# A change to a kernel

A Trainium2 kernel in raw Bass. Each change is traced through the code before it is run; then its result is given, and at the end why.

## The inputs

From the reference program:

~~~python
D_MODEL = 1024
BATCH = 1
SEQ = 256
DEPTH = 2
HEAD_DIM = 64
N_HEADS = D_MODEL // HEAD_DIM
N_HEADS_A = N_HEADS // 4
N_HEADS_B = N_HEADS // 4
N_HEADS_C = N_HEADS - N_HEADS_A - N_HEADS_B
WIDTH_A = N_HEADS_A * HEAD_DIM
WIDTH_B = N_HEADS_B * HEAD_DIM
WIDTH_C = N_HEADS_C * HEAD_DIM
DIFF_DIM = HEAD_DIM // 2
ROPE_THETA = 500000.0
ROPE_FRACTION = 4
Q_BLOCK = 128
MOBA_BLOCK = 256
MOBA_TOPK = 3
MOBA_Q_CHUNK = 32
DILATED_PATTERNS = ((128, 1), (512, 4), (2048, 16))
SW_BLOCK = 128
D_FF = ((8 * D_MODEL // 3 + 255) // 256) * 256
CONV_WIDTH = 3
EPS = 1e-6
NEG_INF = -1e30
DEPTH_2 = 1
SSM_WIDTH = D_MODEL // 2
SSM_GROUP = 16
SSM_GROUPS = SSM_WIDTH // SSM_GROUP
SSM_STATE = 64
DT_MIN = 1e-3
DT_MAX = 1e-1
ATTN_HEADS = 8
ATTN_KV_HEADS = 2
ATTN_WIDTH = ATTN_HEADS * HEAD_DIM
IDX_HEADS = 8
IDX_DIM = 32
TOPK_MAX = 256
ROPE_THETA_2 = 10000.0
NEG_BIG = -1e30
PEER_HEADS = 8
PEER_KEYS = 128
PEER_EXPERTS = PEER_KEYS * PEER_KEYS
PEER_KEY_DIM = 128
PEER_TOPK = 16
def setup_inputs(seed=0):
    out = dict(first_inputs(seed))
    for name, value in second_inputs(seed + 1).items():
        if name != "x":
            out[name + "_2"] = value
    return out
def setup_inputs(seed=0):
    import zlib
    import numpy as np
    out = dict(_drawn_inputs(seed))
    spreads = {}
    factors = {'a_re_2': 200.0,
     'norm_f_g_2': 22.961,
     'a_im_2': 32.4,
     'log_dt_2': 34.992,
     'b_re_2': 35.432,
     'b_im_2': 35.992,
     'c_re_2': 38.952,
     'c_im_2': 38.976}
    for name, (base, spread) in spreads.items():
        noise = np.random.default_rng([zlib.crc32(name.encode()), seed]).standard_normal(out[name].shape)
        drawn = base * np.exp(spread * noise) if base else spread * noise
        out[name] = __import__('jax').numpy.asarray(drawn.astype(out[name].dtype))
    for name, factor in factors.items():
        out[name] = (out[name] * factor).astype(out[name].dtype)
    return out
~~~

## The kernel

This version passes the check below. Parts that the changes do not touch are left out, as marked.

~~~python
import math
from contextlib import ExitStack
import numpy as np
import concourse.bass as bass
from concourse import mybir
F32 = mybir.dt.float32
F32R = mybir.dt.float32r
I32 = mybir.dt.int32
U32 = mybir.dt.uint32
BF16 = mybir.dt.bfloat16
ALU = mybir.AluOpType
ACTF = mybir.ActivationFunctionType
# ... lines 13 to 25 left out
K_ID, K_IOTA, K_MC, K_MD, K_CA, K_SA, K_CI, K_SI, K_INV, K_T = 0, 128, 256, 768, 1280, 1344, 1408, 1440, 1472, 1484
# ... lines 27 to 38 left out
    def up(self, *events):
        self.n += self.step
        for ev in events:
            self.values[ev] = self.n
        return self.sem
class Engine:
    def __init__(self, e, counting):
        self.e, self.counting, self.met = e, counting, {}
    def wait_ge(self, signal, *events):
        if not events:
            value = signal.n
        elif self.counting:
            value = 0
        else:
            value = max(signal.values[ev] for ev in events)
        if value > self.met.get(signal.name, 0):
            self.met[signal.name] = value
            self.e.wait_ge(signal.sem, value)
class Count:
    def then_inc(self, sem, n):
        return self
# ... lines 60 to 68 left out
def program(nc, x_d, pos_d, consts_d, smalls_d, win_d, wout_d, wup_d, wdown_d, rows_d, wu_d, wqkv_d, wqk_d, wga_d, wsm_d,
            wglu_d, wsu_d, wau_d, wout2_d, wpq_d, keys_d, ut_d, vt_d, out_d, spill_d):
    with ExitStack() as ctx:
# ... lines 72 to 75 left out
        ids = scoped(ctx, "ids", 128)
# ... lines 77 to 79 left out
        hw, sel_s = scoped(ctx, "hw", 2304), scoped(ctx, "sel_s", 2304)
# ... lines 81 to 85 left out
        con_s = scoped(early, "con", 1664)
# ... lines 87 to 105 left out
        proj = scoped(sc_2, "proj", 2128)[:, :].rearrange("p (t n) -> p t n", t=2)
# ... lines 107 to 109 left out
        BT = scoped(sc_2, "BT", 1024)[:, :].rearrange("p (j i s) -> p j i s", j=2, i=4)
        cw = scoped(sc_2, "cw", 1024)[:, :]
        gy = scoped(sc_2, "gy", 1024)[:, :].rearrange("p (i t) -> p i t", i=4)
# ... lines 113 to 121 left out
        banks = [ctx.enter_context(nc.psum_tensor(f"bank{i}", [128, 512], F32)) for i in range(8)]
        def signal(name, step=1):
            return Signal(ctx.enter_context(nc.semaphore(name)), name, step)
        pe_out, act_out, dve_out, pool_out = [signal(n) for n in ("pe_out", "act_out", "dve_out", "pool_out")]
# ... lines 126 to 131 left out
        plan, first = [], {}
# ... lines 133 to 138 left out
        for L in range(DEPTH):
            stage(("row", "n", L), [(rows_d[L], 1024, False)])
            stage(("win", L), sum([quarters(win_d[L, n]) for n in range(6)], []))
# ... lines 142 to 144 left out
            stage(("wdown", L), [(wdown_d[L, f], 1024, True) for f in range(NTILE)])
# ... lines 146 to 166 left out
        held, halves_of, before, halved = [], [], {}, {}
# ... lines 168 to 181 left out
        normed = [first["wup", L] for L in range(DEPTH)] + [first["win", 1], first["wpq"]]
        lower = []
        for i in range(n_units):
            if i < 6:
                lower.append("pd"[i % 2])
            elif first["ut"] <= i < first["ut"] + J_GATE:
# ... lines 188 to 194 stand in the diff
            elif i >= first["ut"]:
                lower.append("dp"[i % 2])
            elif i >= first["wpq"]:
                lower.append("dp"[i % 2])
            elif i in (first["wout2"] + 5, first["wout2"] + 7):
                lower.append("d")
            elif i >= first["wglu"]:
                lower.append("p")
            else:
                L = 0 if i < first["row", "n", 1] else 1
                if first["row", "n", L] + 7 <= i < first["wdown", L] - 5 and not (L == 0 and i < first["win", 0] + 6):
                    lower.append("ddp"[i % 3])
                elif first["wdown", L] <= i < first["wdown", L] + 6:
                    lower.append("p")
                elif first["wdown", L] + 6 <= i < first["wdown", L] + NTILE:
# ... lines 210 to 238 left out
        def con(c, n):
            return con_s[:, c - 128:c - 128 + n]
# ... lines 241 to 247 left out
        iota = con(K_IOTA, 128)
        maskC = con(K_MC, 512).rearrange("p (t k) -> p t k", t=2)
        maskD = con(K_MD, 512).rearrange("p (t k) -> p t k", t=2)
# ... lines 251 to 261 left out
        dt_, xr, th, rr, fr = [stat(16) for _ in range(5)]
        sn, cn, sh, e1, kr, ki = [stat(16) for _ in range(6)]
        t16 = [stat(16) for _ in range(4)]
        lam = [stat(1) for _ in range(DEPTH)]
# ... lines 266 to 268 left out
        rlam = [stat(4) for _ in range(2)]
# ... lines 270 to 316 left out
        def pair_of(maps, c):
            return [i for i in (c, c + 1) if 0 <= i < len(maps) and maps[i]]
# ... lines 319 to 322 left out
        att2 = tab_s[:, 0:3072]
        kk_s, ki_s = tab_s[:, 4096:4608], tab_s[:, 4608:4864]
        rel = [sel_s[:, 0:1024].rearrange("p (h s) -> p h s", h=8), tab_s[:, 0:2048].rearrange("p (h s) -> p h s", h=8)]
        sc = [sel_s[:, 1024 + 256 * t:1280 + 256 * t] for t in range(2)]
        mask2 = [sel_s[:, 1536 + 256 * t:1792 + 256 * t] for t in range(2)]
        ya = tab_s[:, 3072:4096].rearrange("p (t n) -> p t n", t=2)
        ropeQ_tmp = [gates[:, 0, 1024:1664], gates[:, 1, 1024:1664], tab_s[:, 0:640], tab_s[:, 4096:4736]]
# ... lines 330 to 339 stand in the diff
        Br = [ssb[:, 1024 + 512 * j:1536 + 512 * j].rearrange("p (n c) -> p n c", n=16) for j in range(2)]
        tmpb = ssb[:, 2048:2560].rearrange("p (n c) -> p n c", n=16)
        Cr, nCi = cw[:, 0:512], cw[:, 512:1024]
        nCr = gy[:, 2:4, :].rearrange("p i t -> p (i t)")
        prod, *turned_z = [a.rearrange("p (a b t) -> p a b t", a=2, b=2) for a in (ssb[:, 0:1024], ssb[:, 1024:2048], ssv[:, 512:1536])]
# ... lines 345 to 348 left out
        srcs2 = [proj[:, :, 128 * j:128 * j + 128] for j in range(4)]
        srcs2 += [kk_s.rearrange("p (t c) -> p t c", t=2)[:, :, 128 * j:128 * j + 128] for j in range(2)]
        srcs2 += [proj[:, :, 768 + 128 * j:896 + 128 * j] for j in range(2)]
        srcs2 += [ki_s.rearrange("p (t c) -> p t c", t=2)]
        maps2 = []
        for t in range(2):
            for h in range(8):
                o = 64 * (h % 2)
                maps2.append((t + 1, qT2[o:o + 64, h // 2, tcols(t)], qT2[o:o + 64, 4 + h // 4, 0:128 * t + 128],
                              [proj[:, k, 640 + 64 * (h // 4):704 + 64 * (h // 4)] for k in range(2)],
# ... lines 359 to 368 left out
        S = RT(4096).rearrange("p (t n c) -> p t n c", t=2, n=16)
# ... lines 370 to 378 left out
        sel = RT(256).rearrange("p (a n) -> p a n", a=2)
# ... lines 380 to 393 left out
        bank_of = {}
        def ps(*item):
            return banks[bank_of[item]][:, :]
# ... lines 397 to 409 left out
        def sp(q):
            q.e.dma_start(x[:, 1, :], x_d[:, 1, :]).then_inc(x1_in.up("x"), 16)
            for i in range(n_units):
# ... lines 413 to 415 left out
                elif j is not None:
# ... lines 417 to 423 left out
        def pe(p):
            emptied = [None] * 8
            turn = [0]
            def rot(of=range(8)):
                turn[0] += 1
                return list(of)[turn[0] % len(of)]
            def claim(b):
                if emptied[b]:
                    p.wait_ge(emptied[b][0], *emptied[b][1:])
# ... lines 433 to 449 left out
            def turned(st, src, ncol, ts, after, of=range(8)):
                for t in ts:
                    for k0, n in parts(st, 0, ncol // 4):
                        b = rot(of)
                        claim(b)
                        p.wait_ge(*after(t, k0 // 4))
                        for k in range(n):
                            m = p.e.transpose(banks[b][:, k * 128:k * 128 + 128], src[:, t, (k0 + k) * 128:(k0 + k + 1) * 128], ids[:, :])
                        m.then_inc(pe_out.up(("T", st, t, k0)), 1)
                        bank_of["T", st, t, k0] = b
                        emptied[b] = (dve_out, ("hT", st, t, k0))
            def turned_whole(st, src, ts):
                for t in ts:
                    for q in range(2):
                        b = rot()
                        claim(b)
                        p.wait_ge(dve_out, ("nrm", st, t))
                        for k in range(4):
                            m = p.e.transpose(banks[b][:, k * 128:k * 128 + 128], src[:, t, (4 * q + k) * 128:(4 * q + k + 1) * 128], ids[:, :])
                        m.then_inc(pe_out.up(("T", st, t, q)), 1)
                        bank_of["T", st, t, q] = b
                        emptied[b] = (dve_out if q else act_out, ("hT", st, t, q))
            def by_tokens(tag, units, n_slabs, cw, nu, kper, off, ready, empties, of=range(8), skew=(), between=None, at=(0, 1), whole=hTw):
                for n in range(n_slabs):
                    bs = [rot(of), rot(of)]
# ... lines 475 to 477 left out
                    for h, t in order:
# ... lines 479 to 483 left out
                        if h == 0:
                            claim(b)
# ... lines 486 to 494 left out
                        if h == nu - 1:
                            bank_of[tag, n, t] = b
                            emptied[b] = empties(n, t)
                            m.then_inc(pe_out.up(("mm", tag, n, t), ("used", i) if t else None), 1)
                        elif t:
# ... lines 500 to 502 left out
            def by_features(tag, u0, n_slabs, kt, c2, off, ready, empties):
                for n in range(n_slabs):
                    i = u0 + n
                    unit(i)
                    for c in range(c2):
                        b = rot()
                        claim(b)
# ... lines 510 to 516 left out
                        bank_of[tag, c2 * n + c] = b
                        emptied[b] = empties(c2 * n + c)
                        m.then_inc(pe_out.up(("mm", tag, c2 * n + c), ("used", i) if c == c2 - 1 else None), 1)
            def run(gen):
                for _ in gen:
                    pass
# ... lines 523 to 532 left out
            def scores(tag, maps, c, ready):
                pair = pair_of(maps, c)
                for i in pair:
                    claim(score_bank(i))
                    ready(i)
                for i in pair:
# ... lines 539 to 541 left out
                    emptied[b] = (dve_out, ("msk", tag, i))
            def weights_turned(tag, maps, buf, c):
                for i in pair_of(maps, c):
                    b = turn_bank(c)
                    if i == c:
                        claim(b)
                    p.wait_ge(act_out, ("ex", tag, i))
                    for k in range(maps[i][0]):
                        o = 1024 + 256 * (i % NB) + 128 * k
                        m = p.e.transpose(banks[b][:, 256 * (i % 2) + 128 * k:256 * (i % 2) + 128 * k + 128], buf[:, o:o + 128], ids[:, :])
                    if i > c:
                        m.then_inc(pe_out.up(("eT", tag, c)), 1)
                        emptied[b] = (act_out if c // 2 % 2 else dve_out, ("eTc", tag, c))
            def weighted(tag, maps, buf, c, ready=None):
                for i in pair_of(maps, c):
# ... lines 557 to 560 left out
                    if oc == 0:
                        claim(ob)
                    mm(banks[ob][:, oc:oc + 64], [(buf[:, 2048 + 256 * (i % NB) + 128 * k:2176 + 256 * (i % NB) + 128 * k], v[k]) for k in range(nk)]
                       ).then_inc(pe_out.up(("pv", tag, i)), 1)
            def kept_streaming(n, b):
                claim(b)
                for k in range(n):
                    p.e.transpose(banks[b][:, 128 * (k % 4):128 * (k % 4) + 128], ids[:, :], ids[:, :])
            p.wait_ge(id_in, "id")
            turned(("n", 0), mix, 8, (0, 1), lambda t, q: (dve_out, ("nrm", ("n", 0), t, q)))
            for L in range(DEPTH):
# ... lines 572 to 575 left out
                def v_ready(i):
                    n = (1, 2, 4, 5)[maps1[i][8]]
                    p.wait_ge(dve_out, ("ev", "win", L, n, 0))
                    p.wait_ge(act_out, ("ev", "win", L, n, 1))
                def qk_turned(js, of=(0, 1)):
                    for j in js:
                        b = rot(of)
                        claim(b)
                        p.wait_ge(pool_out if j // 4 else dve_out, ("rope", L, j // 4))
                        for s in range(2):
                            for t in range(2):
                                m = p.e.transpose(banks[b][:, s * 256 + t * 128:s * 256 + t * 128 + 128], qkv[:, t, qk_cols[j + s]:qk_cols[j + s] + 128], ids[:, :])
                        m.then_inc(pe_out.up(("qkT", L, j)), 1)
                        bank_of["qkT", L, j] = b
                        emptied[b] = (act_out if j // 2 % 2 else dve_out, ("qkT", L, j))
                def out_turned(g, of):
                    b = rot(of)
                    claim(b)
                    p.wait_ge(dve_out, ("mix", L, g))
                    for k in range(2):
                        for t in range(2):
                            m = p.e.transpose(banks[b][:, k * 256 + t * 128:k * 256 + t * 128 + 128], mix[:, t, 256 * g + 128 * k:256 * g + 128 * k + 128], ids[:, :])
                    m.then_inc(pe_out.up(("mT", L, g)), 1)
                    bank_of["mT", L, g] = b
                    emptied[b] = (dve_out, ("mT", L, g))
                def att_steps_of(c):
# ... lines 602 to 605 left out
                    if i == 43:
                        emptied[maps1[i][6]] = (dve_out, ("mix", L, maps1[i][8]))
                def att_quad(m):
                    c = 4 * m
                    if m < 8:
                        for i in (c, c + 1):
                            claim(score_bank(i))
                        for i in range(c, c + 4):
                            qk_ready(i)
                        for i in range(c, c + 4):
                            lo, hi = score_at(maps1, i)
                            mm(banks[score_bank(i)][:, lo:hi], [maps1[i][1:3]]).then_inc(pe_out.up(("sc", ("a", L), i)), 1)
                            emptied[score_bank(i)] = (dve_out, ("msk", ("a", L), i))
# ... lines 619 to 623 left out
                    if i in (7, 15):
                        emptied[maps1[i][6]] = (dve_out, ("mix", L, DIFF, i // 8, "ps"))
                    if i in (23, 31):
                        emptied[maps1[i][6]] = (dve_out, ("mix", L, maps1[i][8]))
                def out_unit(j, halves, between=()):
                    n, h = WOUT[j]
                    i = first["wout", L] + j
                    for t in halves:
# ... lines 632 to 634 left out
                        if h == 0:
                            claim(b)
                        m = mm3(banks[b][:, :], [hT(("n",), 2 * h + k, tcols(t)) for k in range(2)], [unit_pair(i, k, 2, slice(0, 512)) for k in range(2)], h == 0, h == 3,
                                lambda k: p.wait_ge(dve_out, ("mT", L, h)))
                        if h == 3:
                            bank_of[("wout", L), n, t] = b
                            emptied[b] = (dve_out, ("xa", L, t, n))
                            m.then_inc(pe_out.up(("mm", ("wout", L), n, t), ("used", i) if t else None), 1)
                        elif t:
# ... lines 644 to 648 left out
                slabs = by_tokens(("win", L), range(first["win", L], n_units), 6, 512, 4, 2, 0, ready_tokens(("n", L)),
                                  lambda n, t: (act_out if t else dve_out, ("ev", "win", L, n, t)), of=slab_banks, skew=(0,),
                                  between=(lambda: turned(("n", 1), mix, 8, (1,), lambda t, q: (dve_out, ("nrm", ("n", 1), t, q)))) if L else None, at=(3, 0))
                for k in range(24):
                    next(slabs)
# ... lines 654 to 681 left out
                for f in range(NTILE):
                    b = rot()
                    claim(b)
# ... lines 685 to 690 left out
                    bank_of["up", L, f] = b
                    emptied[b] = (dve_out, ("conv", L, f, 1))
                acc = [[rot() for _ in range(2)] for _ in range(2)]
                for f, t in down_order:
                    i = first["wdown", L] + f
                    if t == 0:
                        unit(i)
                    for n in range(2):
                        b = acc[t][n]
                        if f == 0:
                            claim(b)
# ... lines 702 to 704 left out
                        if f == NTILE - 1:
                            bank_of["down", L, t, n] = b
                            emptied[b] = (dve_out, ("xd", L, t, n))
                            m.then_inc(pe_out.up(("down", L, t, n), ("used", i) if t and n else None), 1)
                        elif t and n:
# ... lines 710 to 713 left out
            kept_streaming(30, rot())
            turned_whole(("n", 2), hn2, (1, ))
            def input_unit(c, of):
                i, b = of_kind["u"][c], rot(of)
                unit(i)
                claim(b)
                for k in range(8):
                    whole_at(("n", 2), 0, k // 4)
                    whole_at(("n", 2), 1, k // 4)
                    m = p.e.matmul(banks[b][:, 0:256], unit_whole(i, k, 8, tcols(0)), hTw[:, k, ALLC], start=k == 0, stop=k == 7)
# ... lines 724 to 739 stand in the diff
                yield from by_tokens("wga", of_kind["g"], 3, 512, 4, 2, 0, ready_whole(("n", 2)), lambda n, t: (act_out, ("ev", "wga", n, t)), of=low)
                yield from by_tokens("wga3", of_kind["g"][12:], 1, 512, 4, 2, 0, ready_whole(("n", 2)), lambda n, t: (act_out, ("ev", "wga", 3, t)), of=(5, 6))
            fill = {"q": by_tokens("wqkv", of_kind["q"], 2, 512, 4, 2, 0, ready_whole(("n", 2)), lambda n, t: (act_out, ("ev", "wqkv", n, t)), of=low),
                    "k": by_tokens("wqk", of_kind["k"], 1, 40, 1, 8, 0, ready_whole(("n", 2)), lambda n, t: (act_out, ("ev", "wqk", n, t)), of=low),
                    "g": gates_projected()}
            def state_in(m):
                pair = (2 * m, 2 * m + 1)
                for n in pair:
                    claim(4 + n % 2)
                p.wait_ge(dve_out, ("BT", 0))
                p.wait_ge(act_out, ("BT", 1), ("ev", "u", m // 2))
                for j in range(2):
                    for n in pair:
                        b, o = 4 + n % 2, 32 * (n % 4)
                        s = mm(banks[b][:, 256 * j:256 * j + 256], [(BT[o:o + 32, j, n // 4, :], uT[o:o + 32, n // 4, :])])
                        if j == 1:
                            s.then_inc(pe_out.up(("bu", n)), 1)
                            bank_of["bu", n] = b
                            emptied[b] = (dve_out, ("prod", n))
            def state_out(m):
                pair = (2 * m, 2 * m + 1)
                yb = 6 + m // 2 % 2
                if m % 2 == 0:
                    claim(yb)
# ... lines 764 to 771 left out
                bank_of["ys", m // 2] = yb
                emptied[yb] = (dve_out, ("gy", m // 2))
            def queries_turned(j):
                b = rot(side)
                claim(b)
                if j < 4:
                    p.wait_ge(dve_out, "ropeQ")
                elif j == 4:
                    p.wait_ge(act_out, "dupK")
                elif j == 6:
# ... lines 782 to 785 left out
                for s in range(ns):
                    for t in range(2):
                        m = p.e.transpose(banks[b][:, s * 256 + t * 128:s * 256 + t * 128 + 128], srcs2[j + s][:, t, :], ids[:, :])
                m.then_inc(pe_out.up(("qT2", j)), 1)
                bank_of["qT2", j] = b
                emptied[b] = (act_out, ("qT2", j))
            def index_scores(i):
                pair = (i, i + 1)
                at = [rot(side), rot(side)]
                for b in at:
                    claim(b)
                p.wait_ge(act_out, ("qT2", 6), ("qT2", 8))
                for s in range(2):
                    for i, b in zip(pair, at):
                        t, h = idx_of[i]
                        nk, o = 128 * t + 128, 32 * h
                        m = mm(banks[b][:, nk * s:nk * s + nk], [(qT2[o:o + 32, 6 + s, tcols(t)], qT2[o:o + 32, 8, 0:nk])])
                        if s:
# ... lines 804 to 812 stand in the diff
                        next(fill[kind])
                    for j in Q_TURNS.get((m, f), ()):
                        queries_turned(j)
                    if (m, f) in IDX:
                        index_scores(IDX[m, f])
# ... lines 818 to 820 left out
            next(fill["g"])
            next(fill["g"])
            state_out(7)
            def glu(n):
                i, b = first["wglu"] + n, 7 - n
                unit(i)
                claim(b)
                p.wait_ge(act_out, "gelu")
                for c in range(2):
                    m = mm(banks[b][:, 256 * c:256 * c + 256], [(unit_whole(i, k, 4, tcols(c)), gy[:, k, :]) for k in range(4)])
                m.then_inc(pe_out.up(("used", i), ("glu", n)), 1)
                emptied[b] = (dve_out, ("glu", n))
            up = by_tokens("wsu", range(first["wsu"], n_units), 2, 512, 2, 2, 0, lambda t, k: p.wait_ge(dve_out, ("glu", k // 2)), lambda n, t: (dve_out, ("gs", n, t)), of=(6, 7), whole=gt2)
            def attention_up(t, n):
                b = 2 * t + n
                for h in range(2):
# ... lines 837 to 839 left out
                    if h == 0:
                        claim(b)
# ... lines 842 to 844 left out
                    if h == 1:
                        bank_of["wau", n, t] = b
                        emptied[b] = (dve_out, ("ga", n, t))
                        m.then_inc(pe_out.up(("mm", "wau", n, t), ("used", i) if t else None), 1)
                    elif t:
# ... lines 850 to 852 left out
            def ya_turned(t):
                b = 4 + t
                claim(b)
                p.wait_ge(dve_out, ("ya", t))
                for k in range(4):
                    m = p.e.transpose(banks[b][:, k * 128:k * 128 + 128], ya[:, t, k * 128:k * 128 + 128], ids[:, :])
                m.then_inc(pe_out.up(("T", "ya", t)), 1)
                emptied[b] = (act_out, ("hT", "ya", t))
            def me_turned(t):
                turned("me", gates, 8, (t, ), lambda t, q: (dve_out, ("me", 1, t)), of=range(8) if t else (0, 1, 6, 7, 0, 1, 6, 7))
            for c in range(0, 20, 2):
                scores("d", maps2, c, sel_ready)
                weights_turned("d", maps2, att2, c - 2)
                weighted("d", maps2, att2, c - 4)
                if c in (10, 18):
                    emptied[4 + c // 18] = (dve_out, ("ya", c // 18))
                if c in C_GATES:
                    next(fill["g"])
                if c == C_GLU:
                    run(fill["g"])
                    glu(0)
                    glu(1)
                if c in C_WSU:
                    next(up)
# ... lines 877 to 887 left out
            spare = rot()
# ... lines 889 to 893 left out
            for t in range(2):
                for n in range(0, 16, 4):
                    b = rot()
                    claim(b)
# ... lines 898 to 904 left out
                    bank_of["S", t, n] = b
                    emptied[b] = (act_out if n // 4 % 2 else dve_out, ("S", t, n))
            def hidden(j):
                i, b = first["ut"] + j, hid_bank(j)
                unit(i)
                claim(b)
                m = mm3(banks[b][:, 0:256], [unit_pair(i, k, 8, tcols(0)) for k in range(8)], [hT(("f", 2), k, ALLC) for k in range(8)], True, True, ready_both(("f", 2)))
                m.then_inc(pe_out.up(("used", i), ("hid", j)), 1)
                emptied[b] = (dve_out, ("HG", j)) if gated_before(j) else (act_out, ("H", j))
            def sel_turned(t):
                b = 2 + t
                claim(b)
                p.wait_ge(dve_out, ("picked", t))
                for j, src in enumerate((gt.rearrange("p h k -> p (h k)"), sel[:, 0, :], sel[:, 1, :])):
                    m = p.e.transpose(banks[b][:, j * 128:(j + 1) * 128], src, ids[:, :])
                m.then_inc(pe_out.up(("sel", t)), 1)
                emptied[b] = (dve_out, ("selG", t))
            def gates_of(g):
                b = gate_bank(g)
                claim(b)
# ... lines 925 to 930 left out
                emptied[b] = (dve_out, ("G", g))
            def down(js):
                for t in range(2):
                    for j in js:
# ... lines 935 to 938 left out
                        for n in range(2):
                            b = 4 + 2 * t + n
                            if j == 0:
                                claim(b)
# ... lines 943 to 946 left out
                            elif n and j == 127:
# ... lines 948 to 966 left out
        def act(a):
# ... lines 968 to 1012 left out
            def weights_copied(tag, maps, buf, c):
                if pair_of(maps, c) and c // 2 % 2:
                    a.wait_ge(pe_out, ("eT", tag, c))
                    do(*turned_pair(maps, buf, c), ACTF.Copy, ("eTc", tag, c))
            load(x[:, 0, :], x_d[:, 0, :], x0_in, "x")
            load(ids[:, :], consts_d[:, 0:128], id_in, "id")
# ... lines 1019 to 1021 left out
            stream_up_to(first["win", 0])
            load(con_s[:, 0:K_W - 128], consts_d[:, 128:K_W], con_in, "con")
            load(sml(0, S_W), smalls_d, sml_in, "sml")
            turned(("n", 0), (0, ), 2)
            stream_up_to(first["win", 0] + 1)
            turned(("n", 0), (1, ), 2)
            stream(0)
            for L in range(DEPTH):
# ... lines 1030 to 1037 left out
                def att_step(c):
                    for i in pair_of(maps1, c):
                        exps(("a", L), maps1, att, i)
                    weights_copied(("a", L), maps1, att, c - 2)
                def att_quad(m):
# ... lines 1043 to 1045 left out
                    weights_copied(("a", L), maps1, att, 4 * m - 2)
                for k in range(24):
                    if k == 0 and L:
                        turned(("n", 1), (1,), 2)
                    if k % 4 == 3:
                        a.wait_ge(pe_out, ("mm", ("win", L), k // 4, 1))
                        do(qkv[:, 1, k // 4 * 512:k // 4 * 512 + 512], ps(("win", L), k // 4, 1), ACTF.Copy, ("ev", "win", L, k // 4, 1))
                    qk_turned(QK_TURNS[L].get(k, ()))
                    stream(first["win", L] + k)
# ... lines 1055 to 1118 left out
                        do(cb[f % 4][half], ps("up", L, f)[:, 256 * half:256 * half + 256], ACTF.Identity, ("c", L, f, half), scale=col[:, 2:3], bias=col[:, 3:4])
# ... lines 1120 to 1140 left out
            a.wait_ge(pe_out, ("used", first["wdown", 1] + NTILE - 1))
# ... lines 1142 to 1150 left out
            a.wait_ge(pe_out, ("BT", 1))
            do(BT[:, 1], quad(ps("BT", 1)), ACTF.Copy, ("BT", 1))
            a.wait_ge(dve_out, ("phase", 1))
            do(tab_half[1], tab_half[1], ACTF.Sin, ("tab", 1), scale=SIN_SCALE)
            def queries():
                for n in range(2):
                    for h in range(4):
                        if h == 3:
                            for t in range(2):
                                a.wait_ge(pe_out, ("mm", "wqkv", n, t))
                                do(proj[:, t, n * 512:(n + 1) * 512], ps("wqkv", n, t), ACTF.Copy, ("ev", "wqkv", n, t))
# ... lines 1162 to 1174 left out
                                do(gates[:, t, n * 512:(n + 1) * 512], ps(*tag), ACTF.Sigmoid if n < 3 else ACTF.Copy, ("ev", "wga", n, t))
# ... lines 1176 to 1185 left out
            fill = {"q": queries(), "k": index_queries(), "g": gates_projected()}
            for m, f in [(m, f) for m in range(8) for f in range(len(FILL[m]))]:
                if (m, f) == (N_ROPE + 1, 1):
# ... lines 1189 to 1191 left out
                    a.wait_ge(dve_out, "ropeQ")
# ... lines 1193 to 1206 left out
            a.wait_ge(dve_out, ("gy", 3))
# ... lines 1208 to 1211 left out
            for c in range(0, 20, 2):
# ... lines 1213 to 1218 left out
                if c == C_GLU:
# ... lines 1220 to 1222 left out
                    for n in range(2):
                        a.wait_ge(pe_out, ("glu", n))
# ... lines 1225 to 1248 left out
                    do(S[:, t, n:n + 4, :], quad(ps("S", t, n)), ACTF.Copy, ("S", t, n))
# ... lines 1250 to 1297 left out
        def dve(v):
# ... lines 1299 to 1308 left out
            def tt(out, a, b, op, ev=None, alone=False):
                if not alone:
                    v.wait_ge(dve_out)
                v.e.tensor_tensor(out, a, b, op).then_inc(dve_out.up(ev), 1)
# ... lines 1313 to 1363 left out
            def opening():
                v.wait_ge(pos_in, "pos")
                v.wait_ge(con_in, "con")
# ... lines 1367 to 1446 left out
            def rope(u, half, cos, sin, tmp, ev):
                n = 2 * u.shape[2] * half
                per = tmp[0].shape[1] // n
                ts4 = [tmp[i // per][:, i % per * n:(i % per + 1) * n].rearrange("p (t u f) -> p t u f", t=2, u=u.shape[2]) for i in range(4)]
                x1, x2 = u[:, :, :, 0:half], u[:, :, :, half:2 * half]
                cb_ = cos.unsqueeze(2).broadcast_to([128, 2, u.shape[2], half])
                sb_ = sin.unsqueeze(2).broadcast_to([128, 2, u.shape[2], half])
                tt(ts4[0], x1, cb_, ALU.mult)
                tt(ts4[1], x2, sb_, ALU.mult, alone=True)
                tt(ts4[2], x2, cb_, ALU.mult, alone=True)
                tt(ts4[3], x1, sb_, ALU.mult, alone=True)
                tt(x1, ts4[0], ts4[1], ALU.subtract)
                tt(x2, ts4[2], ts4[3], ALU.add, ev)
            def masked(tag, maps, buf, i):
                nk, mask, scale, b = maps[i][0], maps[i][4], maps[i][5], score_bank(i)
                lo, hi = score_at(maps, i)
                v.wait_ge(pe_out, ("sc", tag, last_score(maps, i)))
                if held_by(maps, i) is not None:
                    v.wait_ge(act_out, ("ex", tag, held_by(maps, i)))
                v.e.tensor_tensor_reduce(buf[:, 256 * (i % NB):256 * (i % NB) + 128 * nk], banks[b][:, lo:hi], mask, -scale, 3e38, ALU.add, ALU.min,
                                         mx[:, i:i + 1]).then_inc(dve_out.up(("msk", tag, i)), 1)
            def weights_copied(tag, maps, buf, c):
                if pair_of(maps, c) and c // 2 % 2 == 0:
                    v.wait_ge(pe_out, ("eT", tag, c))
                    copy(*turned_pair(maps, buf, c), ("eTc", tag, c), alone=True)
# ... lines 1472 to 1498 left out
            stream_up_to(first["win", 0])
# ... lines 1500 to 1502 left out
            for L in range(DEPTH):
# ... lines 1504 to 1534 left out
                def att_step(c):
                    for i in pair_of(maps1, c):
                        masked(("a", L), maps1, att, i)
                    weights_copied(("a", L), maps1, att, c - 2)
# ... lines 1539 to 1541 left out
                def att_quad(m):
                    if m < 8:
                        for i in range(4 * m, 4 * m + 4):
                            masked(("a", L), maps1, att, i)
                    weights_copied(("a", L), maps1, att, 4 * m - 4)
# ... lines 1547 to 1549 left out
                    for _ in range(4):
                        for g in later:
                            next(g, None)
# ... lines 1553 to 1564 left out
                for k in range(24):
                    if k == 0 and L:
                        turned(("n", 1), (1,), 2)
                        v.wait_ge(pe_out, ("mm", ("win", L), 0, 0))
                        copy(qkv[:, 0, 0:512], ps(("win", L), 0, 0), ("ev", "win", L, 0, 0), alone=True)
                    elif k == 0 or k % 4 == 3 and k > 3:
                        v.wait_ge(pe_out, ("mm", ("win", L), k // 4, 0))
                        copy(qkv[:, 0, k // 4 * 512:k // 4 * 512 + 512], ps(("win", L), k // 4, 0), ("ev", "win", L, k // 4, 0), alone=True)
                    if L == 0 and k in OPENING:
                        next(opening_, None)
                    qk_turned(QK_TURNS[L].get(k, ()))
                    stream(first["win", L] + k)
                    if L == 0 and k in STATES:
                        next(constants_, None)
                    if k == 3:
                        v.wait_ge(act_out, "cosP", ("ev", "win", L, 0, 1))
                        rope(view[DIFF], 4, cosp[:, :, 0:4], sinp[:, :, 0:4], spare, ("rope", L, DIFF))
# ... lines 1582 to 1617 left out
                for f in range(NTILE):
# ... lines 1619 to 1622 left out
                        bank = ps("up", L, f)[:, 256 * half:256 * half + 256]
# ... lines 1624 to 1626 left out
                    if L == 0 and f >= 2:
                        next(constants_, None)
                tables = phase_tables(L)
                for f, t in down_order:
                    if f >= 3:
                        next(tables, None)
                    if t and (L or f < NTILE - 1):
                        stream(first["wdown", L] + f)
                    if f == NTILE - 1:
# ... lines 1636 to 1655 left out
                        else:
# ... lines 1657 to 1660 left out
                            if t:
                                stream(first["wdown", L] + f)
# ... lines 1663 to 1670 left out
            tt(Br[0], Bb[0], krb, ALU.mult)
            tt(tmpb, Bb[1], kib, ALU.mult)
            tt(Br[0], Br[0], tmpb, ALU.subtract)
            tt(Br[1], Bb[1], krb, ALU.mult)
            tt(tmpb, Bb[0], kib, ALU.mult)
            tt(Br[1], Br[1], tmpb, ALU.add, "Br")
# ... lines 1677 to 1679 left out
            v.wait_ge(pe_out, ("BT", 0))
            copy(BT[:, 0], quad(ps("BT", 0)), ("BT", 0), alone=True)
            def skipped(n):
                i = n // 4
                v.wait_ge(pe_out, ("ys", n))
                stt(gy[:, i, :], uT[:, i, :], dsk[:, i:i + 1], ps("ys", i)[:, 0:256], ALU.mult, ALU.add, ("gy", i))
            def chosen():
                for t in range(2):
                    s_, m_ = sc[t][:, 0:128 * t + 128], mask2[t][:, 0:128 * t + 128]
                    for h in range(8):
                        r, wcol = rel[t][:, h, :], proj[:, t, 1056 + h:1057 + h]
# ... lines 1691 to 1705 left out
                    tt(m_, m_, maskC[:, t, 0:128 * t + 128], ALU.add, ("sel", t))
            choice = chosen()
# ... lines 1708 to 1721 left out
                for j in range(2):
                    v.wait_ge(dve_out, ("w", n, j))
                    v.e.tensor_tensor_scan(z[:, j, :], rr[:, n:n + 1].broadcast_to([128, 256]), w_in[:, j, :], 0.0, ALU.mult, ALU.add
                                           ).then_inc(dve_out.up(("z", n)), 1)
            product(0)
# ... lines 1727 to 1743 stand in the diff
            def gated_slab(tag, which, n, t):
                sl = gates[:, t, which * 1024 + n * 512:which * 1024 + (n + 1) * 512]
                v.wait_ge(pe_out, ("mm", tag, n, t))
                tt(sl, ps(tag, n, t)[:, :], sl, ALU.mult, ("ga" if which else "gs", n, t))
                if which:
                    s0 = gates[:, t, n * 512:(n + 1) * 512]
                    tt(s0, s0, sl, ALU.add, ("me", n, t))
            v.wait_ge(act_out, "gelu")
            for c in range(0, 20, 2):
# ... lines 1753 to 1767 stand in the diff
                if c in (10, 18):
                    t = c // 18
                    r = rden[:, 8 * t:8 * t + 8]
                    v.wait_ge(act_out, ("ex", "d", 8 * t + 7))
                    reciprocal(r, den[:, 8 * t:8 * t + 8])
# ... lines 1773 to 1791 left out
                    copy(S[:, t, n:n + 4, :], quad(ps("S", t, n)), ("S", t, n), alone=True)
# ... lines 1793 to 1805 left out
            def routing(t):
# ... lines 1807 to 1816 left out
                if t:
                    v.wait_ge(pe_out, ("sel", t - 1))
# ... lines 1819 to 1827 left out
                for c, pp in ((0, pa), (1, pb)):
# ... lines 1829 to 1832 left out
                    reduce_sum(sel[:, c, :].rearrange("p (h k) -> p h k", h=8), oh)
# ... lines 1834 to 1838 left out
            def sel_turned(t):
                bank = banks[2 + t]
                v.wait_ge(pe_out, ("sel", t))
# ... lines 1842 to 1865 left out
            for j in range(128):
                if j in J_SEL:
                    for _ in steps:
                        pass
# ... lines 1870 to 1872 left out
                next(steps, None)
                if j % 5 == 4:
                    next(steps, None)
# ... lines 1876 to 1911 left out
        def pool(g):
# ... lines 1913 to 1920 left out
            def tt(out, a, b, op, ev=None, alone=False):
                if not alone:
                    g.wait_ge(pool_out)
                g.e.tensor_tensor(out, a, b, op).then_inc(pool_out.up(ev), 1)
# ... lines 1925 to 1937 left out
            def rope(u, half, cos, sin, tmp, ev):
                n = 2 * u.shape[2] * half
                per = tmp[0].shape[1] // n
                ts4 = [tmp[i // per][:, i % per * n:(i % per + 1) * n].rearrange("p (t u f) -> p t u f", t=2, u=u.shape[2]) for i in range(4)]
                x1, x2 = u[:, :, :, 0:half], u[:, :, :, half:2 * half]
                cb_ = cos.unsqueeze(2).broadcast_to([128, 2, u.shape[2], half])
                sb_ = sin.unsqueeze(2).broadcast_to([128, 2, u.shape[2], half])
                tt(ts4[0], x1, cb_, ALU.mult)
                tt(ts4[1], x2, sb_, ALU.mult)
                tt(ts4[2], x2, cb_, ALU.mult)
                tt(ts4[3], x1, sb_, ALU.mult)
                tt(x1, ts4[0], ts4[1], ALU.subtract)
                tt(x2, ts4[2], ts4[3], ALU.add, ev)
# ... lines 1951 to 1955 left out
            for L in range(DEPTH):
# ... lines 1957 to 1960 left out
                for k in range(24):
                    if k < 23:
                        stream(first["win", L] + k)
                    if k in ROPES and ROPES[k] != DIFF:
                        g.wait_ge(dve_out, ("ev", "win", L, k // 4, 0), ("rope", L, DIFF))
                        g.wait_ge(act_out, "cosP", ("ev", "win", L, k // 4, 1))
                        rope(view[ROPES[k]], 8, cosp[:, :, 4:12], sinp[:, :, 4:12], spare, ("rope", L, ROPES[k]))
                    if k == 23:
                        stream(first["win", L] + k)
# ... lines 1970 to 1991 left out
                for f, t in down_order:
# ... lines 1993 to 2000 left out
                    if t:
                        stream(first["wdown", L] + f)
                stream(first["row", "n", 1] if L == 0 else first["row", "g"])
            stream(first["row", "n", 2])
            for n in range(16):
# ... lines 2006 to 2012 left out
                if n == 2 * N_ROPE + 1:
# ... lines 2014 to 2017 left out
                    cosA = con(K_CA, 64).rearrange("p (t f) -> p t f", t=2)
                    sinA = con(K_SA, 64).rearrange("p (t f) -> p t f", t=2)
                    g.wait_ge(act_out, ("ev", "wqkv", 1, 1))
# ... lines 2021 to 2048 left out
        def _(e):
            sp(Engine(e, False))
        @block.scalar
        def _(e):
            act(Engine(e, False))
        @block.vector
        def _(e):
            dve(Engine(e, False))
        @block.tensor
        def _(e):
            pe(Engine(e, False))
        @block.gpsimd
        def _(e):
# ... lines 2062 to 2081 left out
    for rot, o in ((8, 0), (16, 4)):
# ... lines 2083 to 2115 left out
    up = np.asarray(i["w_up"]).reshape(DEPTH, 8, 128, 2, NTILE, 128)
# ... lines 2117 to 2164 left out
~~~

## The check

Each version is built for the chip and then run in the instruction-level simulator with its race detector on. The run must end, and the outputs must be finite and agree with the reference within bounds. A version can fail by a data race, a semaphore race, a deadlock, NaN or inf, wrong values, a read of memory that it has not written, or a refusal by the build. The simulator fills memory that was never written with NaN and refuses most reads of bytes that still belong to an earlier tile.

## Change 1, to the kernel above

~~~diff
--- before.py
+++ after.py
@@ -188,7 +188,7 @@
                 lower.append("p")
             elif first["ut"] <= i < first["vt"]:
                 lower.append("d")
-            elif i in (first["win", 1] + 1, first["win", 1] + 3):
+            elif i in (first["win", 1], first["win", 1] + 3, first["wdown", 0] + 3, first["wdown", 0] + 5):
                 lower.append("d")
             elif any(u <= i < u + 4 for u in normed):
                 lower.append("p")
@@ -330,10 +330,10 @@
         ropeI_tmp = [gates[:, 0, 1664:1952], gates[:, 1, 1664:1952], tab_s[:, 640:928], tab_s[:, 4736:5024]]
         ropeK_tmp = [gates[:, 0, 1536:1664], gates[:, 1, 1536:1664], tab_s[:, 928:1056], tab_s[:, 5024:5152]]
         N_ROPE, N_REL = 2, 7
-        Q_TURNS = {(3, 1): (8, 6), (3, 2): (0, 2), (4, 0): (4, )}
+        Q_TURNS = {(3, 1): (8, 6), (3, 2): (0, 2), (5, 2): (4, )}
         idx_of = [(t, h) for t in range(2) for h in range(4)]
         IDX = {(4, 0): 0, (4, 1): 2, (5, 0): 4, (5, 1): 6}
-        CHOICE = {8: 2, 9: 4, 10: 3, 11: 3, 12: 3, 13: 3, 14: 3, 15: 3}
+        CHOICE = {9: 4, 10: 3, 11: 3, 12: 1, 13: 3, 14: 3, 15: 3}
         C_GATES, C_GLU, C_WSU, C_WAU = (0, 2), 4, (6, 8, 12, 14), 16
         gt2 = ssb[:, 0:1024].rearrange("p (c t) -> p c t", c=4)
         Bb = [ssb[:, 512 * j:512 * j + 512].rearrange("p (n c) -> p n c", n=16) for j in range(2)]
@@ -724,16 +724,18 @@
                 m.then_inc(pe_out.up(("mm", "u", c), ("used", i)), 1)
                 bank_of["u", c] = b
                 emptied[b] = (act_out, ("ev", "u", c))
+            def b_turned():
+                for j in range(2):
+                    b = 6 + j
+                    claim(b)
+                    p.wait_ge(dve_out, "Br")
+                    for i in range(4):
+                        m = p.e.transpose(banks[b][:, i * 128:(i + 1) * 128], Br[j][:, 4 * i:4 * i + 4, :].rearrange("p n c -> p (n c)"), ids[:, :])
+                    m.then_inc(pe_out.up(("BT", j)), 1)
+                    bank_of["BT", j] = b
+                    emptied[b] = (act_out if j else dve_out, ("BT", j))
             input_unit(0, range(8))
-            for j in range(2):
-                b = rot()
-                claim(b)
-                p.wait_ge(dve_out, "Br")
-                for i in range(4):
-                    m = p.e.transpose(banks[b][:, i * 128:(i + 1) * 128], Br[j][:, 4 * i:4 * i + 4, :].rearrange("p n c -> p (n c)"), ids[:, :])
-                m.then_inc(pe_out.up(("BT", j)), 1)
-                bank_of["BT", j] = b
-                emptied[b] = (act_out if j else dve_out, ("BT", j))
+            turn[0] += 2
             low, side = [0, 1, 2, 3], (2, 3)
             def gates_projected():
                 low[:] = [0, 1]
@@ -804,9 +806,13 @@
                             m.then_inc(pe_out.up(("idx", i)), 1)
                             bank_of["idx", i] = b
                             emptied[b] = (act_out, ("rel", i))
+            next(fill["q"])
+            b_turned()
             state_in(0)
             for m in range(8):
                 for f, kind in enumerate(FILL[m]):
+                    if (m, f) == (0, 0):
+                        continue
                     if kind == "u":
                         input_unit((m + 1) // 2, low if m < 2 else side)
                     else:
@@ -1727,17 +1733,17 @@
             for n in range(16):
                 products_summed(n)
                 scanned(n)
+                if n == 2 * N_ROPE + 1:
+                    cosA = con(K_CA, 64).rearrange("p (t f) -> p t f", t=2)
+                    sinA = con(K_SA, 64).rearrange("p (t f) -> p t f", t=2)
+                    v.wait_ge(act_out, ("ev", "wqkv", 1, 1))
+                    rope(proj[:, :, 0:512].rearrange("p t (u d) -> p t u d", d=64), 32, cosA, sinA, [w[:, 0:512] for w in ropeQ_tmp], "ropeQ")
                 if n < 15:
                     product(n + 1)
                 if n < 2:
                     ts(x[:, n, :], mix[:, n, :], rstg[:, n:n + 1], None, ALU.mult, None)
                 if n % 4 == 1 and n > 1:
                     skipped(n - 2)
-                if n == 2 * N_ROPE + 1:
-                    cosA = con(K_CA, 64).rearrange("p (t f) -> p t f", t=2)
-                    sinA = con(K_SA, 64).rearrange("p (t f) -> p t f", t=2)
-                    v.wait_ge(act_out, ("ev", "wqkv", 1, 1))
-                    rope(proj[:, :, 0:512].rearrange("p t (u d) -> p t u d", d=64), 32, cosA, sinA, [w[:, 0:512] for w in ropeQ_tmp], "ropeQ")
                 for _ in range(CHOICE.get(n, 0)):
                     next(choice)
             skipped(15)
@@ -1753,15 +1759,15 @@
                 if c == 8:
                     for _ in choice:
                         pass
+                if c == C_GLU + 2:
+                    for n in range(2):
+                        v.wait_ge(act_out, ("glu", n))
+                        tt(gt2[:, 2 * n:2 * n + 2, :], gy[:, 2 * n:2 * n + 2, :], banks[7 - n][:, :].rearrange("p (c t) -> p c t", c=2), ALU.mult, ("glu", n))
                 for i in pair_of(maps2, c):
                     masked("d", maps2, att2, i)
                 weights_copied("d", maps2, att2, c - 2)
                 if c < 8:
                     next(choice, None)
-                if c == C_GLU + 2:
-                    for n in range(2):
-                        v.wait_ge(act_out, ("glu", n))
-                        tt(gt2[:, 2 * n:2 * n + 2, :], gy[:, 2 * n:2 * n + 2, :], banks[7 - n][:, :].rearrange("p (c t) -> p c t", c=2), ALU.mult, ("glu", n))
                 if c in (C_WSU[1] + 2, C_WSU[3] + 2):
                     for t in range(2):
                         gated_slab("wsu", 0, (c - C_WSU[1]) // 6, t)
~~~

### Trace

1. The diff, in order.
   - Hunk 1: in `lower`, `first["win", 1]` replaces `first["win", 1] + 1` as a "d" unit, and `first["wdown", 0] + 3` and `+ 5` become "d".
   - Hunk 2: `Q_TURNS` moves turn 4 from (4, 0) to (5, 2). `CHOICE` drops n=8 and takes 1 step instead of 3 at n=12.
   - Hunk 3: the B transposes become `b_turned`, on fixed banks 6 and 7, with `turn[0] += 2`.
   - Hunk 4: one `next(fill["q"])` runs before `b_turned`, and the loop skips (0, 0).
   - Hunk 5: on VectorE, `ropeQ` at n=5 moves ahead of `product(6)`.
   - Hunk 6: at c=6 the `glu` products move ahead of `masked`.

2. Hunk 1. The unit `first["win", 1]` falls in `any(u <= i < u + 4 for u in normed)`, so without the new line it would be "p"; `win+1` now falls there. Units `wdown+3` and `wdown+5` would be "p" from `first["wdown", L] <= i < first["wdown", L] + 6`. Does VectorE pass through these units at all? It calls `stream(first["wdown", L] + f)` and `stream(first["win", L] + k)` on its own queue, and other units there are already "d". The `halved` bookkeeping and the body of `stream` are left out. On the printed lines the list is the one source for both sides, so the change is one of assignment.

3. Hunk 3, bank numbers. Formerly two `rot()` calls advanced `turn` by 2. Now `turn[0] += 2` does it, so `q` starts on the same banks of `low` as before. Could banks 6 and 7 still hold live data? `claim(b)` waits on `emptied[b]`, whatever the last owner was. Afterwards `emptied[6] = (dve_out, ("BT", 0))` and `emptied[7] = (act_out, ("BT", 1))`. `state_out(0)` claims `yb = 6`, and `state_out(2)` claims 7, so both wait for the copies. `state_in` uses 4 and 5, and `q` uses 0 to 3. No shared bank is unguarded. The copies read `ps("BT", j)` through `bank_of`, which is set in the function.

4. Could a claim of 6 or 7 wait on something that itself waits for BT? A close claimant of a bank is `input_unit(0, range(8))`, emptied by `("ev", "u", 0)` on ScalarE; the `turned_whole` calls before it rotate over all eight banks too. ScalarE copies BT 1 just after left-out lines 1142 to 1150, so where it evacuates u 0 is not printed; even then a collision needs unit 0 to have landed on bank 6 or 7. No cycle shows in what is printed.

5. Hunk 4. The generator `fill["q"]` gives 8 steps (2 slabs of 4). One is taken early and (0, 0) is skipped. The skip drops one fill step whatever its kind; `FILL` is left out, so that `FILL[0][0]` is "q" is not printed. `Q_TURNS` and `IDX` have no entry at (0, 0), so `continue` loses no turn. If the kind is "q", the total is unchanged. The first step has h=0: it claims two banks of `low` and does not increment `("mm", "wqkv", ...)` before h=3, so ScalarE has nothing to evacuate there. Does its unit wait on an engine stuck at BT? VectorE waits `pe_out ("BT", 0)` only after "Br". The pattern `stream(first["win", L] + k)` at trip k goes with consumption, which suggests units are prepared ahead; the body is left out. No printed line makes the first q unit depend on BT.

6. PE order is now q0, BT, `state_in(0)`. `state_in(0)` still waits `dve_out ("BT", 0)` and `act_out ("BT", 1)`, so the moved block keeps its consumers behind it. `b_turned` itself keeps `p.wait_ge(dve_out, "Br")`.

7. Hunk 2, turn 4. `srcs2[4]` and `srcs2[5]` view `kk_s`, `tab_s[:, 4096:4608]`. Does anything overwrite those columns between (4, 0) and (5, 2)? `ropeQ_tmp[3]` is `tab_s[:, 4096:4736]`, cut to 512 columns, which is the same range; but `ropeQ` precedes "dupK", since ScalarE waits `dve_out, "ropeQ"` at about (3, 1). `rel[1]` covers 0:2048, `att2` 0:3072 and `ya` 3072:4096, so none touches it. The turn still waits `act_out "dupK"`.

8. Banks for turn 4: `rot(side)` picks 2 or 3, last held by index scores 6 or 7, emptied by `("rel", i)`. ScalarE must produce that before its own copy of turn 4. Index scores 4 and 5 at (5, 0) give up both banks for 6 and 7 at (5, 1), so prompt evacuation is already required there. ScalarE's loop runs over the same (m, f) pairs; its body is left out. (5, 2) needs `len(FILL[5]) >= 3`; the length is not printed. The readers, `scores("d", ...)`, come after the whole loop, and the wait in `sel_ready` is unprinted.

9. Choice counts: before, 2+4+6·3 = 24 steps; now 4+3+3+1+3+3+3 = 20. Then c=0, 2, 4, 6 add 4, and c=8 drains the rest before `masked` for i=8, where t=1 begins. Is `("sel", 0)` ready before `masked("d", ..., 0)`? It must be within 20 steps. The loop `for h in range(8)` suggests one step per head, then selection rounds; the yields are in left-out lines 1691 to 1705. The count cannot be formed, so this remains a risk and not a finding. Starting later, at n=9, only eases the wait for `rel`.

10. Hunk 5. At n=5 VectorE now waits `act_out ("ev", "wqkv", 1, 1)` before `product(6)`. Could PE be unable to finish wqkv without product 6? `state_in(3)` claims banks 4 and 5, emptied by products 4 and 5, both issued before this wait. `state_in(4)` needs products 6 and 7. Its place lies in left-out lines, but `queries_turned(0)` at (3, 2) waits for "ropeQ", so all q steps precede (3, 2). By the pairing of pairs with m, `state_in(4)` comes at the end of m=3. The wait can be met.

11. `skipped(3)` also comes after `ropeQ` now. It frees bank 6, which `state_out(4)` claims much later. The rope's first `tt` waits for all earlier `dve_out`, and its temporaries (`gates`, `tab_s`) are apart from `prod` in `ssb[:, 0:1024]`. The Trainium skill warns that a same-engine read after write on VectorE needs a semaphore; `tt` without `alone` supplies it at the two dependent steps.

12. Hunk 6. At c=6 VectorE waits `act_out ("glu", n)`. ScalarE does these at `C_GLU` = 4, needing PE's `glu(0)` and `glu(1)` at c=4. Those follow scores 4 and the turn of c=2, fed by VectorE's work at c ≤ 4. Nothing there needs `masked(6)`. The outputs go to `gt2` in `ssb[:, 0:1024]`, whose scan products ended with n=15, and PE's `up` waits `dve_out ("glu", k // 2)`. No cycle forms.

13. Weighing: every moved access keeps its wait. The riskiest new access is the BT transposes into banks 6 and 7, closed by `claim(b)` and the matching `emptied[b]`. What remains open rests on unprinted lists (`FILL`, the yields of `chosen`, the streaming body); the likeliest loss there would be a deadlock. The forecast is a pass.

Verdict before the run: it passes the check (chance of passing: 77 in 100).

### Result

The version failed with a data race.

~~~text
RaceCondition: Single-core race (core 0)
READ(sel_s) without proper synchronization with prior op WRITE(sel_s) which is DVE instruction #1001, but this READ is only synchronized with DVE instructions through #1000.
Prior Instruction I-5757 : DVE TensorTensor wait:S[dve_out]>=782 out=[dt.float32@sel_s_set+1792:[[2304, 128], [1, 256]]] in=[dt.float32@sel_s_set+1792:[[2304, 128], [1, 256]], dt.float32@con_set+384:[[1664, 128], [1, 256]]] op=AluOpType.add  update:S[dve_out]++1
Current Instruction I-5759 : DVE TENSOR_TENSOR_REDUCE_ADD_MIN wait:S[pe_out]>=572 out=[dt.float32@tab_set:[[8192, 128], [1, 256]], dt.float32@sta_set+532:[[768, 128], [1, 1]]] in=[dt.float32@bank0_set:[[512, 128], [1, 256]], dt.float32@sel_s_set+1792:[[2304, 128], [1, 256]], 300000000000000000000000000000000000000, -0.125] isa_opcode=174 verify=True op_name=TENSOR_TENSOR_REDUCE_ADD_MIN rd1_en=True subdim=0 shape=CustomDveShape.TTSS imm2=0.0 row=2 perf_max=0 stateful=False 
~~~

## Trying a fix

The write is the `tt(m_, m_, maskC..., ("sel", t))` ending `chosen` for t=1: `sel_s` offset 1792 is `mask2[1]`. The reader is the `tensor_tensor_reduce` in `masked`, very likely for i=8 at c=8. The write is VectorE #1001; the reader is covered only through #1000. `masked` waits for `pe_out` and perhaps `act_out`, never for the mask, and queue order does not cover that. Formerly `CHOICE` and c<8 allowed 28 steps, and the `glu` `tt` calls followed c=6's step, their `dve_out` wait covering a finished choice. Now 24 steps are allowed, so the last choice write can directly precede `masked`. The repair must wait for `("sel", 1)`; after the drain at c=8 covers every count and keeps both moves. `mask2[0]` is followed by waiting t=1 work.

~~~diff
--- before.py
+++ after.py
@@ -1760,4 +1760,5 @@
                     for _ in choice:
                         pass
+                    v.wait_ge(dve_out, ("sel", 1))
                 if c == C_GLU + 2:
                     for n in range(2):
~~~

After the drain the generator is exhausted, so `("sel", 1)` is recorded in `dve_out` whichever trip took the last step. VectorE then waits for its own earlier increment before `masked` reads `mask2[1]`; that increment needs nothing later, so no deadlock comes from it. Space and counts stay as they are. The risk is a second fault behind this one, in the later trips or in values if `rel[1]` were overwritten too early; no earlier report points there. Chance of passing: 88 in 100.

The patched version passed the check.

The pass confirms that waiting for `("sel", 1)` closes the reported pair; the patched version was not run on a chip. It cures the fault and keeps both moves, giving up only freedom to start `masked` at c=8 before the mask is written. "`mask2[0]` is followed by waiting t=1 work" guesses at left-out yields: `masked` at c=0 has no printed wait for `("sel", 0)`. The pass shows that pair ordered in this version, but the printed lines do not show by what.

## Why change 1 failed

The deciding rule is that some wait on VectorE's side must cover the write of the mask before `masked` reads it; the `pe_out` and `act_out` waits in `masked` did not cover this one. It comes from the message and agrees with the Trainium skill's VectorE page, where queue order does not make a same-engine read after write safe and stale tails were measured. So a chip may read stale mask values. Before the change, if the 28 steps finished `chosen`, as the pass of that version suggests, the `v.wait_ge(dve_out)` inside the `glu` calls happened to stand between the last mask write and its reader. The yields are left out, so whether the last write now comes at c=6 or in the drain at c=8 is not shown; neither place has that wait after it.

The trace in hindsight. Step 9 wrote that c=8 "drains the rest before `masked` for i=8" and treated issue before the reader as enough. It asked about `("sel", 0)` but never about a wait for `("sel", 1)`. Step 12 tested the moved `glu` block for a cycle and for its own output in `gt2`, and did not list the wait that moved with it. Step 13's "every moved access keeps its wait" is not enough for a pass: the last mask write now comes after the waits that had stood between it and `masked`.

Step 11 had already cited the rule that decides the case. Applied at c=6 and c=8, it would have shown no wait for `dve_out` in the printed lines between the last choice step and i=8. The recount of 24 and 20 steps is right. Step 9's "only eases the wait for `rel`" is false, since the two steps dropped at n=8, like the two at n=12, also push the last mask write closer to its reader. Step 13 was wrong to rank the BT transposes as the riskiest access, and to expect a deadlock as the likeliest loss from what it left open, the yields of `chosen` among it: the loss was a race.

To carry over. When an instruction that waits for all earlier work of its own engine is moved, check which later readers relied on that wait, especially when the same change also delays the writes they read.
